# A change to a kernel

A Trainium2 kernel in Tile. Each change is traced through the code before it is run; then its result is given, and at the end why.

## The inputs

From the reference program:

~~~python
D_MODEL = 1024
BATCH = 1
SEQ = 1024
DEPTH = 1
DEC_BATCH = 8
DEC_SEQ = 1
PAST_LEN = 1024
PAGE_SIZE = 128
HEAD_DIM = 64
NSA_HEADS = 8
NSA_KV_HEADS = 2
NSA_REP = NSA_HEADS // NSA_KV_HEADS
CMP_LEN = 32
CMP_STRIDE = 16
SEL_LEN = 64
SEL_TOPK = 16
WINDOW = 512
Q_BLOCK = 128
ROPE_THETA = 10000.0
GDN_HEADS = 4
GDN_DK = 128
GDN_DV = 128
CONV_W = 4
GDN_CHUNK = 64
NSA_Q_W = NSA_HEADS * HEAD_DIM
NSA_KV_W = NSA_KV_HEADS * HEAD_DIM
GDN_QK_W = GDN_HEADS * GDN_DK
GDN_V_W = GDN_HEADS * GDN_DV
GDN_CONV_CH = 2 * GDN_QK_W + GDN_V_W
MIX_W = NSA_Q_W + GDN_V_W
IN_W = NSA_Q_W + 6 * NSA_KV_W + 3 * NSA_HEADS + GDN_CONV_CH + GDN_V_W + 2 * GDN_HEADS
_FF_RAW = -(-8 * D_MODEL // 3)
D_FF = -(-_FF_RAW // 256) * 256
NEG = -1e30
SEL_BONUS = 1e4
EPS = 1e-6
kernel_name = 'hybrid_nsa_gdn_decode_step'
F32 = jnp.float32
_drawn_inputs = setup_inputs
def setup_inputs(seed: int = 0) -> dict:
    key = jax.random.key(seed)
    ks = jax.random.split(key, 20)
    n_pages = PAST_LEN // PAGE_SIZE
    n_pool = DEC_BATCH * n_pages * 5 // 4
    w_buf = min(WINDOW, PAST_LEN)
    G, dh = NSA_KV_HEADS, HEAD_DIM
    nrm = jax.random.normal
    page_table = jax.random.permutation(ks[0], n_pool)[:DEC_BATCH * n_pages].reshape(DEC_BATCH, n_pages).astype(jnp.int32)
    return {
        'x_prompt': nrm(ks[1], (BATCH, SEQ, D_MODEL), F32),
        'x_sample': nrm(ks[2], (DEC_BATCH, DEC_SEQ, D_MODEL), F32),
        'cache_nsa_kv': nrm(ks[3], (DEPTH, n_pool, PAGE_SIZE, 4, G, dh), F32),
        'cache_nsa_win': nrm(ks[4], (DEPTH, DEC_BATCH, w_buf, 2, G, dh), F32),
        'state_gdn_S': 0.1 * nrm(ks[5], (DEPTH, DEC_BATCH, GDN_HEADS, GDN_DK, GDN_DV), F32),
        'state_gdn_conv': nrm(ks[6], (DEPTH, DEC_BATCH, CONV_W - 1, GDN_CONV_CH), F32),
        'page_table': page_table,
        'norm_mix': 1.0 + 0.02 * nrm(ks[7], (DEPTH, D_MODEL), F32),
        'w_in': nrm(ks[8], (DEPTH, D_MODEL, IN_W), F32) * D_MODEL ** -0.5,
        'nsa_cmp_pe': 0.1 * nrm(ks[9], (DEPTH, 2, CMP_LEN, dh), F32),
        'nsa_cmp_w': nrm(ks[10], (DEPTH, 2, CMP_LEN, dh, dh), F32) * (CMP_LEN * dh) ** -0.5,
        'gdn_conv_w': 0.5 * nrm(ks[11], (DEPTH, CONV_W, GDN_CONV_CH), F32),
        'gdn_a_log': jnp.log(jax.random.uniform(ks[12], (DEPTH, GDN_HEADS), F32, 1.0, 16.0)),
        'gdn_dt_bias': jnp.log(jnp.expm1(jax.random.uniform(ks[13], (DEPTH, GDN_HEADS), F32, 0.001, 0.1))),
        'gdn_norm': 1.0 + 0.02 * nrm(ks[14], (DEPTH, GDN_DV), F32),
        'w_out': nrm(ks[15], (DEPTH, MIX_W, D_MODEL), F32) * MIX_W ** -0.5,
        'norm_ffn': 1.0 + 0.02 * nrm(ks[16], (DEPTH, D_MODEL), F32),
        'w_gate_up': nrm(ks[17], (DEPTH, D_MODEL, 2 * D_FF), F32) * D_MODEL ** -0.5,
        'w_down': nrm(ks[18], (DEPTH, D_FF, D_MODEL), F32) * D_FF ** -0.5,
        'norm_final': 1.0 + 0.02 * nrm(ks[19], (D_MODEL,), F32),
    }
def setup_inputs(seed=0):
    import zlib
    import numpy as np
    out = dict(_drawn_inputs(seed))
    spreads = {}
    factors = {'gdn_norm': 6.652, 'norm_ffn': 4.133, 'norm_final': 2.824}
    for name, (base, spread) in spreads.items():
        noise = np.random.default_rng([zlib.crc32(name.encode()), seed]).standard_normal(out[name].shape)
        drawn = base * np.exp(spread * noise) if base else spread * noise
        out[name] = __import__('jax').numpy.asarray(drawn.astype(out[name].dtype))
    for name, factor in factors.items():
        out[name] = (out[name] * factor).astype(out[name].dtype)
    return out
~~~

## The kernel

This version passes the check below. Parts that the changes do not touch are left out, as marked.

~~~python
from contextlib import ExitStack
from itertools import chain
import numpy as np
import concourse.bass as bass
import concourse.tile as tile
from concourse import mybir
from concourse._compat import with_exitstack
F32 = mybir.dt.float32
F32R = mybir.dt.float32r
BF = mybir.dt.bfloat16
I32 = mybir.dt.int32
AF = mybir.ActivationFunctionType
OP = mybir.AluOpType
AX = mybir.AxisListType
D = 1024
T = 1024
# ... lines 17 to 69 left out
def hybrid_step(ctx, tc, A, O):
    nc = tc.nc
    mm, tr = nc.tensor.matmul, nc.tensor.transpose
    V, S, G = nc.vector, nc.scalar, nc.gpsimd
# ... lines 74 to 83 left out
    def pool(name, bufs=1, side="left", space=None):
# ... lines 85 to 98 left out
    m_scr = dram.tile([D, NT], F32, name="m_scr")
# ... lines 100 to 114 left out
        live = [[0.0, None, g] for g in streams]
# ... lines 116 to 130 left out
        V.tensor_tensor(l, src, h.bitcast(F32), op=OP.subtract)
# ... lines 132 to 155 left out
    be = mp.tile([128, 9, 4], F32, name="be")
# ... lines 157 to 174 left out
    def softplus(pool, x, shape):
        e = pool.tile(shape, F32, name="spe")
        V.scalar_tensor_tensor(e, x, -1.0, x, op0=OP.mult, op1=OP.max)
        S.activation(e, e, AF.Exp, scale=-1.0)
        s1, z2, r1 = (pool.tile(shape, F32, name=n) for n in ("sp1", "sp2", "spr"))
        V.tensor_scalar(s1, e, 2.0, None, op0=OP.add)
        V.reciprocal(s1, s1)
        V.tensor_tensor(s1, s1, e, op=OP.mult)
        V.tensor_tensor(z2, s1, s1, op=OP.mult)
# ... lines 184 to 186 left out
        V.scalar_tensor_tensor(r1, r1, 1.0, s1, op0=OP.add, op1=OP.mult)
        V.tensor_scalar(e, x, 0.0, None, op0=OP.max)
        V.scalar_tensor_tensor(r1, r1, 2.0, e, op0=OP.mult, op1=OP.add)
# ... lines 190 to 193 left out
    def conv_channels(start, pc, xh, xl):
# ... lines 195 to 206 left out
        for m in (4, 5, 6, 7, 8, 9, 10, 11, 0, 1, 2, 3):
# ... lines 208 to 217 left out
            S.activation(acc, raw[:, 0:T], AF.Copy, scale=tap[:, 0:1])
# ... lines 219 to 257 left out
    def in_proj(left):
# ... lines 259 to 267 left out
        def load(px, ts):
            out = []
            for t in ts:
                src, n, c0 = tokens(t)
                x = px.tile([128, D], F32, name="x", bufs=9)
# ... lines 273 to 275 left out
        def normalise(px, xt):
            v = px.tile([128, 3], F32, name="v")
            V.memset(v, 1.0)
            for i, (n, c0, x) in enumerate(xt):
                sq = px.tile([128, D], F32, name="xsq", bufs=1)
                S.activation(sq[:n], x[:n], AF.Square, accum_out=v[:n, i:i + 1])
            m = len(xt)
            V.tensor_scalar(v[:, :m], v[:, :m], 1.0 / D, EPS, op0=OP.mult, op1=OP.add)
# ... lines 284 to 308 left out
        def weights(pw, cols, ncol, loaded=None, raw8=None):
            wh, wl = [], []
            for k in range(8):
# ... lines 312 to 316 left out
                S.activation(h[:, :ncol], raw[:, :ncol], AF.Copy, scale=gain[:, k:k + 1])
# ... lines 318 to 482 left out
    def gating(gp):
# ... lines 484 to 489 left out
        S.activation(be, gab[:, :, 28:32], AF.Exp, scale=-1.0)
        V.tensor_scalar(be, be, 1.0, None, op0=OP.add)
        V.reciprocal(be, be)
        V.tensor_scalar(nbe, be[:, :8], -1.0, None, op0=OP.mult)
        gf = ga[:, :8].rearrange("p c h -> p (c h)")
        p = bank("gd")
        mm(p[:, 0:32], lhsT=uinc, rhs=gf, start=True, stop=True)
        mm(p[:, 32:64], lhsT=ones, rhs=gf, start=True, stop=True)
# ... lines 498 to 502 left out
        V.tensor_tensor(kgs, pt, gc, op=OP.subtract)
# ... lines 504 to 506 left out
    HB = [128, 4, 128]
    def sumsq(gw, pv, tag):
        sq = gw.tile(HB, F32, name="sq", bufs=1)
        S.activation(sq, pv, AF.Square)
        ss = gw.tile([128, 4], F32, name=tag + "ss")
        V.tensor_reduce(out=ss, in_=sq, op=OP.add, axis=AX.X)
        V.tensor_scalar(ss, ss, EPS, None, op0=OP.add)
        return rsqrt(gw, ss, [128, 4], tag)
# ... lines 515 to 594 left out
            Y, XTn, Xn, Z = tiles("Y"), tiles("XTn"), tiles("Xn"), tiles("Z")
# ... lines 596 to 699 left out
        V.tensor_tensor(aq, p, aq, op=OP.mult)
# ... lines 701 to 703 left out
    def scan_output(gw, out, c, qg, aq, vn, S0, zt):
# ... lines 705 to 710 left out
        sq = gw.tile(HB, F32, name="sq", bufs=1)
        S.activation(sq, p, AF.Square)
        os_ = gw.tile([128, 4], F32, name="oss")
        V.tensor_reduce(out=os_, in_=sq, op=OP.add, axis=AX.X)
# ... lines 715 to 825 left out
    def small_streams(cw, cst, start, done, tail):
# ... lines 827 to 840 left out
        with pool("rs", 1, "right") as op:
# ... lines 842 to 942 left out
    def score_maxima(aw, st, q, g, i):
# ... lines 944 to 949 left out
        for br, nm, n, k0 in ((0, "c", 64, 0), (1, "s", nk, 0), (2, "w", nw_, w0)):
            full = n - n % 512
            pieces = [(a, 512) for a in range(0, full, 512)] + ([(full, n - full)] if n > full else [])
            for y, (a, w) in enumerate(pieces):
                per = min(4, 512 // w)
                for h0 in range(0, 4, per):
# ... lines 956 to 978 left out
                    for h in range(per):
                        S.activation(pv[:, h], pv[:, h], AF.Exp, bias=nb[:, y, br, h0 + h:h0 + h + 1],
                                     accum_out=sm[:, y, br, h0 + h:h0 + h + 1])
# ... lines 982 to 1009 left out
        V.tensor_tensor(sm, sm, pw.bitcast(F32), op=OP.mult)
        s1, t1, z2, r1 = (aw.tile(sh, F32, name=n) for n in ("s1", "t1", "z2", "r1"))
        V.tensor_scalar(s1, sm, 1.0, None, op0=OP.add)
# ... lines 1013 to 1015 left out
        V.tensor_tensor(z2, t1, t1, op=OP.mult)
# ... lines 1017 to 1023 left out
        V.scalar_tensor_tensor(r1, r1, 1.0, t1, op0=OP.add, op1=OP.mult)
# ... lines 1025 to 1084 left out
    def sample_gdn_body(gw):
# ... lines 1086 to 1095 left out
        sq = gw.tile([128, 64], F32, name="sg_sq", bufs=1)
        csf = cs[:, 0:8].rearrange("p m b -> p (m b)")
        V.tensor_tensor(sq, csf, csf, op=OP.mult)
        p = bank("g")
        mm(p[:, 0:64], lhsT=ones, rhs=sq, start=True, stop=True)
        ss = gw.tile([128, 64], F32, name="sg_ss", bufs=1)
        V.tensor_scalar(ss, p[:, 0:64], EPS, None, op0=OP.add)
        yield 0.6, 3.0
        rs = rsqrt(gw, ss, [128, 64], "sg")
        V.tensor_scalar(rs[:, 0:32], rs[:, 0:32], 128 ** -0.5, None, op0=OP.mult)
        kq = gw.tile([128, 2, 4, 8], F32, name="sg_kq", bufs=1)
        V.tensor_tensor(kq.rearrange("p a h b -> p (a h b)"), csf, rs, op=OP.mult)
        q_, k_ = kq[:, 0], kq[:, 1]
        qk = gw.tile([128, 4, 8], F32, name="sg_qk", bufs=1)
        V.tensor_tensor(qk, q_, k_, op=OP.mult)
# ... lines 1111 to 1137 left out
        V.tensor_tensor(vn, vn, bt, op=OP.mult)
        V.tensor_tensor(o, pv[:, :, 0], eg, op=OP.mult)
        V.tensor_tensor(qk, qk, vn, op=OP.mult)
        V.tensor_tensor(o, o, qk, op=OP.add)
# ... lines 1142 to 1156 left out
        sq = gw.tile([128, 32], F32, name="sg_sq2", bufs=1)
        of = o.rearrange("p h b -> p (h b)")
        V.tensor_tensor(sq, of, of, op=OP.mult)
        p = bank("g")
        mm(p[:, 0:32], lhsT=ones, rhs=sq, start=True, stop=True)
        ss = gw.tile([128, 32], F32, name="sg_ss2", bufs=1)
        V.tensor_scalar(ss, p[:, 0:32], 1.0 / 128, EPS, op0=OP.mult, op1=OP.add)
        ro = rsqrt(gw, ss, [128, 32], "so")
        V.tensor_tensor(of, of, ro, op=OP.mult)
        S.activation(zs, zs, AF.Silu)
        V.scalar_tensor_tensor(o, o, nw, zs, op0=OP.mult, op1=OP.mult)
# ... lines 1168 to 1171 left out
    def sample_attention_body(cw, cst, sa, sw):
# ... lines 1173 to 1199 left out
        S.activation(gt, gab[:8, 8, :24], AF.Exp, scale=-1.0)
        V.tensor_scalar(gt, gt, 1.0, None, op0=OP.add)
# ... lines 1202 to 1210 left out
        for grp in range(2):
# ... lines 1212 to 1279 left out
            def soft(k, a, b):
                V.tensor_reduce(out=nb[:, k:k + 1], in_=Sc[:, a:b], op=OP.max, axis=AX.X, negate=True)
                S.activation(Sc[:, a:b], Sc[:, a:b], AF.Exp, bias=nb[:, k:k + 1], accum_out=sm[:, k:k + 1])
# ... lines 1283 to 1374 left out
        at.tiles, at.pool = H, hp
        return at
    def residual(op, hT):
        for t in range(9):
            n, c0 = (128, 128 * t) if t < 8 else (NB, T)
            raw = op.tile([128, D], F32, name="xraw", bufs=1)
            ld(raw[:n], xp[c0:c0 + n] if t < 8 else xs)
            x = op.tile([128, D], F32R, name="xr", bufs=1)
# ... lines 1383 to 1450 left out
    def norm_stats(op, hT, r, c):
# ... lines 1452 to 1454 left out
        S.activation(acc[:, :n0], hT(0, t0), AF.Square)
        yield
        sq = []
        for m in range(1, 9):
            if m < 8:
                sq.append(op.tile([128, 384], F32, name="mraw", bufs=2))
                S.activation(sq[-1][:, :n0], hT(m, t0), AF.Square)
            if m > 1:
                (V if m % 2 == 0 or c == 2 else G).tensor_tensor(acc[:, :n0], acc[:, :n0], sq[m - 2][:, :n0], op=OP.add)
# ... lines 1464 to 1470 left out
        for x, a, n in pieces(c):
            V.tensor_scalar(v[:n, x:x + 1], p[:n, x:x + 1], 1.0 / D, EPS, op0=OP.mult, op1=OP.add)
# ... lines 1473 to 1496 left out
    def token_sums(hT, B, hp, tw):
# ... lines 1498 to 1507 left out
        for n in ("T3", "T2", "T1"):
# ... lines 1509 to 1518 left out
        yield from parts("T1", ha[:, :, n1])
# ... lines 1520 to 1529 left out
    def gu_raw(gw, k2, cols, slot=None):
# ... lines 1531 to 1538 left out
        (eng or V).tensor_tensor(l, src, h.bitcast(F32), op=OP.subtract)
    def pair_tiles(gw, ht, u, slots=range(7)):
# ... lines 1541 to 1545 left out
    def plain_weights(gw, j, dst, slots, eng=None):
# ... lines 1547 to 1619 left out
    ORDER = ("X", (0, 0)), ("V", "T3"), ("X", "T2"), ("Y", (1, 0)), ("X", "T1"), ("V", "T4"), ("X", (1, 1))
# ... lines 1621 to 1687 left out
    def combo(pools, b, x, shape, dtype=F32R):
        name = SLOT[b]
        return pools[name[0] == "T"].tile(shape, dtype, name=name + "hl"[x])
# ... lines 1691 to 1697 left out
    def group_build(pools, r, g, C, spare=None):
# ... lines 1699 to 1703 left out
        def part(step, b, src):
            def hi():
                c = combo(pools, b, g % 2, [128, 2, 2, HN])
# ... lines 1707 to 1719 left out
        if spare is not None:
# ... lines 1721 to 1729 left out
            part(11, "T1", t1)
# ... lines 1731 to 1744 left out
        part(14, "T1", b11)
        part(18, "T3", b12)
        part(22, "T2", b22)
        part(28, "T4", b21)
        return run(plan, 36)
    def down_raw(gw, v):
        raw = gw.tile([128, 4, 256], F32, name=f"q{9 - v % 2}")
        g, m = v // 4, v % 4
        ld(raw, A['w_down'][0, 128 + 512 * g:640 + 512 * g, 256 * m:256 * m + 256].rearrange("(k p) c -> p k c", p=128))
        return [raw[:, 2 * k:2 * k + 2, 128 * x:128 * x + 128] for x in range(2) for k in range(2)]
    def down_tiles(gw, tw, v):
        t = [(tw if x == 13 else gw).tile([128, 2, 2, 256], F32R, name=f"q{x}")
             for x in ((13, 11, 12, 10) if v % 2 else (4, 5, 6, 7))[:2 if straight(v // 4) else 4]]
        return [t[n // 2][:, n % 2] for n in range(4 if straight(v // 4) else 7)]
    def straight_pair(C, w, acc, m, prep):
        for x in range(2):
            for h in range(2):
                p = ps_now[0].tile([128, 2, 512], F32, name="Z", bufs=4)[:, :, :258]
                for q in range(2):
                    for k2 in range(2):
                        bh, bl = C[k2, h]
                        for k in range(2):
                            c = slice(128 * k, 128 * k + 128)
                            for j, (y, b) in enumerate(((0, bh), (0, bl), (1, bh))):
                                mm(p[:, q], lhsT=w[2 * x + k2][:, y, c], rhs=b[:, k, 258 * q:258 * q + 258],
                                   start=k2 == 0 and k == 0 and j == 0, stop=k2 == 1 and k == 1 and j == 2)
                        next(prep, None)
                a = acc(m + x, slice(HN * h, HN * h + HN)).rearrange("p (q n) -> p q n", q=2)
                V.tensor_tensor(a, a, p, op=OP.add)
    def down_pair(C, w, acc, m, prep, first):
        banks = {}
        for n, (tag, b) in enumerate(ORDER):
            new = tag not in banks
            if new:
                banks[tag] = ps_now[0].tile([128, 2, 512], F32, name="Z", bufs=4)
            p = banks[tag][:, :, :258]
            bh, bl = C[b]
            for q in range(2):
                for k in range(2):
                    c = slice(128 * k, 128 * k + 128)
                    for j, (x, y) in enumerate(((0, bh), (0, bl), (1, bh))):
                        mm(p[:, q], lhsT=w[n][:, x, c], rhs=y[:, k, 258 * q:258 * q + 258],
                           start=new and k == 0 and j == 0, stop=k == 1 and j == 2, skip_group_check=True)
                if not q:
                    next(prep, None)
            m1, h = ((0, 0), (1, 1), (1, 0), (0, 0), (1, 1), (1, 0), (0, 1))[n]
            a = acc(m + m1, slice(HN * h, HN * h + HN)).rearrange("p (q n) -> p q n", q=2)
            if first and n in (0, 1, 2, 6):
                S.copy(a, p)
            else:
                V.tensor_tensor(a, a, p, op=OP.add)
            next(prep, None)
    def last_weights(gw, pools):
        gs, wd = [], []
        gf = combo(pools, "T1", 1, [128, D], F32)
        ld(gf, _ap(A['norm_final'], 0, [[0, 128], [1, D]]))
        for x, j in enumerate((0, 21)):
            for dst, b, src in ((gs, ((0, 0), "T3")[x], g_scr[j]),
                                (wd, ("T2", (1, 0))[x], A['w_down'][0, 128 * j:128 * j + 128])):
                n = src.shape[-1]
                raw = gw.tile([128, n], F32, name=f"q{2 * x + (dst is wd)}")
                ld(raw, src)
                t = combo(pools, b, 1, [128, 2, n])
                S.copy(t[:, 0], raw)
                V.tensor_tensor(t[:, 1], raw, t[:, 0].bitcast(F32), op=OP.subtract)
                dst.append((t[:, 0], t[:, 1]))
                yield
        yield gs, wd, gf
    def last_down(fw, pools, acc, gs, wd, gf):
        for t in range(9):
            c0 = 128 * t if t < 8 else NT - 128
            y = combo(pools, ("T4", (1, 1))[t % 2], 1, [128, D], F32)
            p = ps_now[0].tile([128, 1024], F32, name="Y", bufs=3)
            for hf in range(2):
                cc = slice(512 * hf, 512 * hf + 512)
                for m in range(4 * hf, 4 * hf + 4):
                    mm(p[:, 128 * m:128 * m + 128], lhsT=acc(m, slice(c0, c0 + 128)), rhs=ident, is_transpose=True,
                       start=m == 4 * hf, stop=False)
                for n, (gh, gl_) in enumerate(gs):
                    h, l = wd[n]
# ... lines 1825 to 1831 stand in the diff
            V.tensor_scalar(u, ss, -0.5, None, op0=OP.mult)
# ... lines 1833 to 1842 stand in the diff
    mix_stack.close()
    with tail, pool("hn") as hp, pool("gw") as gw:
        gff = gw.tile([128, 8], F32, name="gff")
        ld(gff, _ap(A['norm_ffn'], 0, [[1, 128], [128, 8]]))
        B = {(k, n): [hp.tile([128, 4, HN], F32R, name=f"b{k}{n}{x}") for x in "hl"] for k in range(2) for n in range(2)}
        with pool("psc", space=PSUM) as ps:
            psum_phase(ps, mm=4, Y=2)
            S, V, G = InOrder(tc, S), InOrder(tc, V), InOrder(tc, G)
            op = oq
            wo, mix, wraw = last_out
            wraw.append(out_raw(op, 4, gw, 12))
            w0 = [gw.tile([128, 2, 512], F32R, name=f"q{x}") for x in range(4)]
            p0 = plain_weights(gw, 0, w0, (8, 7))
            next(p0)
            n2 = CUTS[2][1]
            cut = slice(CUTS[2][0], NT)
            norm = [norm_ffn(op, hT, rn, B, gff, c) for c in range(3)]
            raws = [mix_raw(op, 2, k, ("mraw", "sqo")[k // 2]) for k in range(4)]
            next(norm[0])
            banks = []
            NE = 5
            for m in range(NE):
                if m > 1:
                    wo.append(out_weights(op, m, wraw[m - 2], gw, ((4, 5), (6, 9), (10, 11))[m - 2], (V, G)[m % 2]))
                banks.append(bank("g" if m % 3 == 2 else "mm")[:, :n2])
                out_part(banks[m], wo[m], mix, range(4), n2)
            def mixes(ks):
                for k in ks:
                    h = op.tile([128, 384], F32R, name="mh", bufs=8)
                    l = op.tile([128, 384], F32R, name="ml", bufs=8)
                    split(h[:, :n2], l[:, :n2], raws[k][:, :n2])
                    mix.append((k, h, l))
            for x in range(3):
                next(norm[0])
            mixes((0, 1))
            next(norm[0])
            mixes((2, 3))
            for _ in norm[0]:
                pass
            next(norm[1])
            stats = norm_stats(op, hT, rn, 2)
            keep = Stores()
            for m in range(8):
                if m >= NE:
                    banks.append(bank("g" if m % 3 == 2 else "mm")[:, :n2])
                out_part(banks[m], wo[m], mix, range(4, 8) if m < NE else range(8), n2)
                V.tensor_tensor(hT(m, cut), hT(m, cut), banks[m], op=OP.add)
                keep.flush()
                keep.put(h_scr[m][:, cut], hT(m, cut))
                next(stats)
                if m < 2:
                    wo.append(out_weights(op, m + 5, eng=(V, G)[m]))
                elif m == 2:
                    wo.append(out_weights(op, 7, None, gw, (4, 5), G))
                next(norm[1], None)
                if m > 2:
                    next(p0, None)
            keep.flush()
            for x in norm[0], norm[1], p0:
                for _ in x:
                    pass
            s0, s1 = (ring(gw, "si", 10, [128, NT]) for _ in range(2))
            w1 = [gw.tile([128, 2, 512], F32R, name=f"q{x}") for x in (4, 5, 6, 9)]
            p1 = plain_weights(gw, 21, w1, (7, 8))
            todo, pools = [], [hp]
            def last_norm():
                next(stats)
                yield
                yield from p1
                next(norm[2])
                yield
                yield from norm[2]
                op_stack.close()
                pools.append(tail.enter_context(pool("tw", 1, "right")))
                todo.append(token_sums(hT, B, hp, pools[1]))
            early = last_norm()
            def before():
                for _ in range(3):
                    next(early, None)
            def after():
# ... lines 1923 to 1930 left out
            sums, tw = todo[0], pools[1]
# ... lines 1932 to 1945 left out
        with pool("psd", space=PSUM) as ps:
# ... lines 1947 to 1957 left out
            for u in range(20):
# ... lines 1959 to 1963 left out
                else:
# ... lines 1965 to 1968 left out
                    prep = both(pair_weights(w_next, *a[0]), group_build(pools, gr, 0, C[0], spare))
# ... lines 1970 to 1977 left out
        with pool("psf", space=PSUM) as ps:
# ... lines 1979 to 1982 left out
            for v in range(20):
# ... lines 1984 to 1990 left out
                if i == 0:
                    if g in (0, 2):
                        res = [combo(pools, b, 1, [128, 2, NT], F32) for b in ("T4", "T1")]
# ... lines 1994 to 1996 left out
                    if g < 4:
                        build = group_build(pools, group_raw(gw, g + 1), g + 1, C[g + 1])
                    else:
                        build = last_weights(gw, pools)
# ... lines 2001 to 2018 left out
        with pool("pse", space=PSUM) as ps:
            psum_phase(ps)
            last_down(gw, pools, acc, *[x for x in last if x][0])
# ... lines 2022 to 2042 left out
~~~

## The check

Each version is built for the chip and then run in the instruction-level simulator with its race detector on. The run must end, and the outputs must be finite and agree with the reference within bounds. A version can fail by a data race, a semaphore race, a deadlock, NaN or inf, wrong values, a read of memory that it has not written, or a refusal by the build. The simulator fills memory that was never written with NaN and refuses most reads of bytes that still belong to an earlier tile. Tile gives a tile its slot at its first write; tiles of one tag take their slots in the order in which the code first writes them, while other ready work may be reordered; a deadlock over slots is found when the kernel is built.

## Change 1, to the kernel above

~~~diff
--- before.py
+++ after.py
@@ -1825,7 +1825,9 @@
                     for k, (a, b) in enumerate(((gh, h), (gh, l), (gl_, h))):
                         mm(p[:, cc], lhsT=a[:, c0:c0 + 128], rhs=b[:, cc], start=False, stop=n == 1 and k == 2)
             ss = fw.tile([128, 1], F32, name="yss", bufs=2)
-            S.activation(y, p, AF.Square, accum_out=ss)
+            sq = combo(pools, "T1", 0, [128, D], F32)
+            S.activation(sq, p, AF.Square, accum_out=ss)
+            V.tensor_tensor(y, p, gf, op=OP.mult)
             V.tensor_scalar(ss, ss, 1.0 / D, EPS, op0=OP.mult, op1=OP.add)
             rs, v, u = (fw.tile([128, 1], F32, name="rs_" + x + "y") for x in "ytu")
             V.tensor_scalar(rs.bitcast(I32), ss.bitcast(I32), -0.5, 1597463007.0, op0=OP.mult, op1=OP.add)
@@ -1833,10 +1835,12 @@
             for _ in range(3):
                 V.scalar_tensor_tensor(v, rs, u, rs, op0=OP.mult, op1=OP.mult)
                 V.scalar_tensor_tensor(rs, v, 1.5, rs, op0=OP.add, op1=OP.mult)
-            V.scalar_tensor_tensor(y, p, rs, gf, op0=OP.mult, op1=OP.mult)
             if t < 8:
+                S.activation(y, y, AF.Copy, scale=rs)
                 ld(y_p[0, c0:c0 + 128], y)
             else:
+                S.activation(y[:, :512], y[:, :512], AF.Copy, scale=rs)
+                V.tensor_scalar(y[:, 512:], y[:, 512:], rs, None, op0=OP.mult)
                 ld(y_s[:, 0], y[120:128])
     tail = ExitStack()
     hT, rn, oq, op_stack, last_out = mixers(tail)
~~~

### Trace

1. The diff, hunk by hunk.
 - Hunk 1 stops `S.activation(..., AF.Square, accum_out=ss)` from writing `y`. It writes a new tile `sq = combo(pools, "T1", 0, [128, D], F32)`, and `V.tensor_tensor(y, p, gf, op=OP.mult)` is added.
 - Hunk 2 removes `V.scalar_tensor_tensor(y, p, rs, gf, ...)`. For t < 8, ScalarE scales `y` in place by `rs`. For t = 8, ScalarE scales columns 0..511 and VectorE columns 512..1023.
 - Touched: PSUM tag `Y` (two banks per tile), the h slot of `T1`, the `y` slots, `ss` and `rs`.

2. Does `sq` overlay `gf`? `combo` names its tile `SLOT[b] + "hl"[x]`. `gf` comes from `combo(pools, "T1", 1, ...)`, so it ends in "l", while `sq` uses x = 0 and ends in "h". These are different tags, so `gf` keeps its slot through t = 8. The other tiles alive in the tail (`gs`, `wd`, `y`) all pass x = 1 as well. The table `SLOT` is left out, but the final letter alone separates `sq` from each of them.

3. What held the h slot earlier? `part` takes `combo(pools, b, g % 2, [128, 2, 2, HN])`, so even groups use x = 0 and the last group, g = 4, can hold it. Its tiles are operands of the matmuls for v = 16..19, all written in the code before `last_down`. `sq` is first written at t = 0, after those matmuls, and Tile makes that write wait for the slot's release. Every such reader comes earlier in program order, so the wait can be met. Could `acc` sit there? Its definition is left out, but it accumulates through groups built under both parities, and `part(14, "T1", b11)` takes this tag, so a long-lived resident would already be in conflict.

4. Space: `sq` takes 1024 × 4 = 4096 bytes per partition. A group tile on this naming takes 2·2·HN·4 bytes. With HN = 516 (two spans of 258), that is 8256 bytes, so the slot is large enough where the group tile made it. No tight total can be formed from the printed lines.

5. Trips over `sq`: t = 0 writes it; t = 1 makes a new tile of that tag. The earlier one has a single accessor, the Square, which has no reader to wait for, so its release follows that instruction. t = 4 and t = 8 go the same way. Nothing reads `sq`, so no unwritten bytes are consumed.

6. Do ScalarE and VectorE now collide on `p`? Previously the Square's write of `y` ordered it before the VectorE pass. Now the Square and `V.tensor_tensor(y, p, gf, ...)` both only read `p`, with no data edge between them. The Trainium skill's PSUM page says that even a read against a read by two engines on one bank and quadrant raises a collision. Tile, however, serializes any same-bank pair of two engines within a tensor. Both reads lie in one tile `p`, so they are ordered.

7. `y` at t = 0: VectorE writes all 1024 columns, ScalarE rewrites them in place, then `ld(y_p[0, c0:c0 + 128], y)` reads; the dependencies are RAW and WAW on one tile. At t = 2 the `T4` slot returns, and its first writer, now VectorE, waits for the store of t = 0. At t = 8, `y[:, :512]` and `y[:, 512:]` are disjoint and cover the row; the store of `y[120:128]` follows both. c0 = NT − 128 matches the last eight tokens.

8. `rs` has a new reader on ScalarE. On the next trip VectorE writes a new `rs_yy` tile. If the pool has one slot, that write waits for the scaling of trip t. ScalarE's order is Square(t), scale(t), Square(t+1), while VectorE's is product(t), Newton steps(t), product(t+1). scale(t) needs only VectorE work of trip t, so no cycle closes, even with the `InOrder` wrappers. At t = 8 both engines read `rs`, and neither alters it.

9. Legality: `V.tensor_tensor` has one PSUM input and one SBUF input, within the one-PSUM limit of the skill's PSUM page. `AF.Copy` with a [128,1] scale already occurs with `scale=tap[:, 0:1]`; `rs` has that shape and is fp32. The last `tensor_scalar` is an SBUF multiply whose operands start at partition 0.

10. Values: formerly p·rs·gf, now (p·gf)·rs, which differs only by fp32 rounding. `ss` still sums the squares of raw `p`. The Square reads `p` and no longer writes `y`, so nothing squares the weighted product.

11. Forecast: no fault found. The riskiest new access is the ScalarE Square beside the VectorE product on the same banks of `p`, closed by Tile's same-bank ordering within `p`. Next is `sq` in the T1 h slot, closed by x = 0 against x = 1 in `combo` and by group 4's readers all coming earlier. A remaining doubt is the unseen `SLOT`. The version should pass.

Verdict before the run: it passes the check (chance of passing: 88 in 100).

### Result

The version passed the check.

## Why change 1 passed

A near version deadlocked:

~~~text
DeadlockException: Deadlock detected!
Tile T1l_19410 (needed by I-19411, InstActivation from kernel.py::65) is waiting for a slot of tag 'T1l' (without tag= or offset=, a tile's tag is its name) of pool 'tw' (bufs=1); all of that tag's slots are held by T1l_19025.
Tile Y_19508 (needed by I-19509, InstMatmult from kernel.py::1821) is waiting for a slot of tag 'Y' (without tag= or offset=, a tile's tag is its name) of pool 'pse' (bufs=3); all of that tag's slots are held by Y_19388, Y_19428, Y_19468.
If the tiles on a line above must be live at the same time, raise bufs= for their tag or give some of them another tag.
  line 2043, in kernel: with tile.TileContext(nc) as tc:
~~~

From that version to this one:

~~~diff
--- before.py
+++ after.py
@@ -1826,5 +1826,5 @@
                         mm(p[:, cc], lhsT=a[:, c0:c0 + 128], rhs=b[:, cc], start=False, stop=n == 1 and k == 2)
             ss = fw.tile([128, 1], F32, name="yss", bufs=2)
-            sq = combo(pools, "T1", 1, [128, D], F32)
+            sq = combo(pools, "T1", 0, [128, D], F32)
             S.activation(sq, p, AF.Square, accum_out=ss)
             V.tensor_tensor(y, p, gf, op=OP.mult)
~~~

`combo` names a tile `SLOT[b]` plus "h" or "l". In the passing version `sq = combo(pools, "T1", 0, ...)` becomes T1h, while `gf = combo(pools, "T1", 1, ...)` is T1l. `gf` is read by `V.tensor_tensor(y, p, gf, op=OP.mult)` on all nine trips, so its slot cannot be freed before the last one. The 0 keeps `sq` off that slot.

The near version differs only in that index. Its message says T1l_19410, needed by an InstActivation, waits for tag T1l of pool `tw` (bufs=1), held by T1l_19025. That holder is likely `gf` and the waiter likely the `sq` of t = 0; the message names neither. The Square then waits for a slot that is free only after products of later trips. Those trips need `Y` tiles: the three held (likely t = 0, 1, 2) are not released, because none of their Squares, the first and the two queued behind it for the same slot, has read its `p`, and Y_19508, likely t = 3, gets none. The cycle closes.

The deciding rule, from the message: with bufs=1, tiles of one tag that must be live together deadlock. In the passing version each T1h tile in `last_down` has the Square as its only accessor, and its previous users in the printed lines are the even groups, whose matmuls are all written before `last_down`.

The trace in hindsight. The forecast was right, and step 2 decided it: `gf` ends in "l", `sq` in "h". The recounts hold: 4096 bytes for `sq`, 2·2·516·4 = 8256 for a group tile, c0 = NT − 128 on the ninth trip. Step 3's remark on `acc` rests on left-out lines and leans on the passing code. The doubt about `SLOT` is settled as far as the T1h slot can be obtained; the message confirms tag T1l in `tw` with one buffer. The pass settles nothing about PSUM collisions on a chip.

To carry over. When a change takes scratch from a single-buffer tag, work out the full tag name and check that no tile under it is still read by later trips of the same loop.
